# A change to a kernel

A Trainium2 kernel in raw Bass. Each change is traced through the code before it is run; then its result is given, and at the end why.

## The inputs

From the reference program:

~~~python
D_MODEL = 1024
BATCH = 1
SEQ = 512
DEPTH = 2
DEC_BATCH = 8
DEC_SEQ = 8
PAST_LEN = 2048
PAGE_SIZE = 128
N_EVEN = (DEPTH + 1) // 2
N_ODD = DEPTH // 2
ALPHA = (2 * DEPTH) ** 0.25
BETA = (8 * DEPTH) ** -0.25
LN_EPS = 1e-5
RMS_EPS = 1e-6
F32 = jnp.float32
A_WIDTH = D_MODEL // 2
POOL_WINDOWS = (2, 4, 8, 16)
A_GROUPS = len(POOL_WINDOWS)
A_GROUP_DIM = A_WIDTH // A_GROUPS
POOL_BUF = max(POOL_WINDOWS) - 1
B_WIDTH = D_MODEL // 2
B_HEADS = 4
B_HEAD_DIM = B_WIDTH // B_HEADS
CHUNK = 128
EVEN_IN = A_WIDTH + 2 * B_WIDTH
C_WIDTH = D_MODEL // 2
C_HEAD_DIM = 64
C_HEADS = C_WIDTH // C_HEAD_DIM
C_DECAY_LORA = 64
C_ICLR_LORA = 64
C_GATE_LORA = 128
C_COLS = 3 * C_WIDTH + C_DECAY_LORA + C_ICLR_LORA + C_GATE_LORA
RWKV_GN_EPS = 64e-5
D_HEADS = 8
D_NOPE = 64
D_ROPE = 32
D_VDIM = 64
Q_LORA = 256
KV_LORA = 128
D_WIDTH = D_HEADS * D_VDIM
D_COLS = Q_LORA + KV_LORA + D_ROPE
ODD_IN = C_COLS + D_COLS
MLA_SCALE = (D_NOPE + D_ROPE) ** -0.5
ROPE_BASE = 10000.0
~~~

The reference program's inputs, by name, type and shape:

~~~text
x_prompt: float32 [1, 512, 1024]
x_sample: float32 [8, 8, 1024]
state_pool_buf: float32 [1, 8, 15, 512]
state_rwkv: float32 [1, 8, 8, 64, 64]
state_shift: float32 [1, 8, 1, 1792]
cache_ckv: float32 [1, 160, 128, 128]
cache_kpe: float32 [1, 160, 128, 32]
page_table: int32 [8, 16]
ln_g: float32 [2, 2, 1024]
ln_b: float32 [2, 2, 1024]
w_in_even: float32 [1, 1024, 1536]
pool_w: float32 [1, 4, 128, 128]
pool_scale: float32 [1, 512]
sgu_ln_g: float32 [1, 512]
sgu_ln_b: float32 [1, 512]
sgu_w: float32 [1, 4, 128, 128]
sgu_b: float32 [1, 4, 128]
w_out_even: float32 [1, 1024, 1024]
w_in_odd: float32 [1, 1024, 2208]
rwkv_mu: float32 [1, 1792]
rwkv_w0: float32 [1, 512]
rwkv_w2: float32 [1, 64, 512]
rwkv_a0: float32 [1, 512]
rwkv_a2: float32 [1, 64, 512]
rwkv_g2: float32 [1, 128, 512]
rwkv_kk: float32 [1, 512]
rwkv_ka: float32 [1, 512]
rwkv_rk: float32 [1, 512]
rwkv_gn_g: float32 [1, 512]
rwkv_gn_b: float32 [1, 512]
mla_gq: float32 [1, 256]
mla_gkv: float32 [1, 128]
mla_wuq: float32 [1, 256, 768]
mla_wuk: float32 [1, 8, 128, 64]
mla_wuv: float32 [1, 8, 128, 64]
w_out_odd: float32 [1, 1024, 1024]
w_router: float32 [1024, 16]
router_bias: float32 [16]
w_gate: float32 [2, 16, 1024, 256]
w_up: float32 [2, 16, 1024, 256]
w_down: float32 [2, 16, 256, 1024]
~~~

## The kernel

This version passes the check below. Parts that the changes do not touch are left out, as marked.

~~~python
from contextlib import ExitStack
import numpy as np
import concourse.bass as bass
from concourse import mybir
ALU = mybir.AluOpType
ACT = mybir.ActivationFunctionType
AX = mybir.AxisListType
F32 = mybir.dt.float32
P = 128
D_MODEL = 1024
KC = D_MODEL // P
SEQ = 512
DEC_B, DEC_T = 8, 8
NS = DEC_B * DEC_T
T = SEQ + NS
ROWS = [P] * (SEQ // P) + [NS]
NT = len(ROWS)
# ... lines 18 to 33 left out
HD = 64
# ... lines 35 to 38 left out
N_EXP, EPG, NG = 16, 4, 4
# ... lines 40 to 44 left out
BIG = 1e30
SLOT = 2048
NSLOT = 5
def constant_table():
# ... lines 49 to 66 left out
    put("future", np.where(t <= i, 0.0, BIG))
# ... lines 68 to 92 left out
    put("unseen", np.where(seen, 0.0, BIG).reshape(P, -1))
# ... lines 94 to 97 left out
    put("iota", np.tile(np.arange(N_EXP) - float(N_EXP), (P, 1)))
# ... lines 99 to 127 left out
    before = lambda *names: [(name, t - 1, 0) for name in names] if t > 0 else []
    after = lambda *names: halves(t + 1, *names)
# ... lines 130 to 137 left out
    before = lambda *names: [(name, t - 1, 0) for name in names]
# ... lines 139 to 174 left out
FRONT = [("o", 0), ("p", 0), ("o", 1), ("mT", 0), ("p", 1), ("rt", 0), ("o", 2), ("mT", 1), ("p", 2), ("rt", 1),
         ("o", 3), ("mT", 2), ("p", 3), ("rt", 2), ("o", 4), ("p", 4), ("mT", 3), ("pos", 0), ("rt", 3),
         ("mT", 4), ("rt", 4), ("pos", 1)]
EARLY = [("o", 0), ("p", 0), ("o", 1), ("p", 1)]
FRONTS = [FRONT, [("mT", 0), ("o", 2), ("rt", 0)] + FRONT[FRONT.index(("mT", 1)):]]
assert sorted(EARLY + FRONTS[1]) == sorted(FRONT)
BATCHES = [(0, 3), (3, NT)]
C_ORDER = [12, 13, 4, 5, 6, 7, 0, 1, 2, 3, 8, 9, 10, 11]
PREPARE_JOBS = {"c": 2, "decay": 1, "iclr": 2, "norm": 2, "dT": 1, "bonus": 2, "cum": 1}
PREPARE = ([("c", 0), ("rms", 0), ("c", 1), ("ranks", 0), ("rope", 0), ("c", 2), ("iclr", 0), ("iclr", 1), ("decay", 0),
            ("latents", 0), ("c", 3), ("iclr", 2), ("iclr", 3), ("decay", 1), ("decay", 2), ("dT", 0), ("dT", 1), ("dT", 2),
            ("c", 4), ("dT", 3), ("dT", 4), ("decay", 3), ("decay", 4), ("key", 0), ("c", 5), ("key", 1), ("c", 6),
            ("norm", 0), ("key", 2), ("c", 7), ("norm", 1), ("key", 3), ("c", 8), ("norm", 2), ("bon", 0), ("bon", 1),
# ... lines 188 to 191 left out
for layer in range(LAYERS):
# ... lines 193 to 218 left out
def job(name, i=0):
    first, n = JOBS[name]
    assert 0 <= i < n, (name, i)
    return first + i
# ... lines 223 to 238 left out
BLOCKS = []
FIRST_EXPERT_BLOCK = []
BLOCK_AT = {}
def block(key, last_job):
    BLOCK_AT[key] = len(BLOCKS)
    BLOCKS.append((key, last_job))
# ... lines 245 to 248 left out
for layer in range(LAYERS):
    if layer == 1:
        for i, n in enumerate((7, 8, 6, 2, 3, 0, 1, 4, 5)):
            block(("oin", n), job(f"c{C_ORDER.index(2 * n + 1)}", 1) if n < 7 else job(f"dtok{NT - 1}"))
            if i % 3 == 2:
                for _ in range(2):
                    block(("scratch", f"{i}{_}"), None)
# ... lines 256 to 266 left out
LOADED = [n for n, (key, _) in enumerate(BLOCKS) if key[0] != "scratch"]
# ... lines 268 to 279 left out
def pack(spec, width, parts):
    out = np.zeros((P, width), np.float32)
# ... lines 282 to 285 left out
def lay_out(i):
    f = lambda name: np.asarray(i[name])
    rep = lambda a: np.broadcast_to(a.reshape(1, -1), (P, a.size))
# ... lines 289 to 368 left out
def program(nc, A, outs):
    ctx = ExitStack()
    with ctx:
# ... lines 372 to 386 left out
        work = sb("work", WORK)
# ... lines 388 to 436 left out
        logits_ready = sem("logits_ready")
        scores_ready = sem("scores_ready")
# ... lines 439 to 485 left out
        def bank(n, *shape):
            b = banks[n % NBANK]
            if not shape:
                return b[:, :]
            m = int(np.prod(shape))
            names = "abcd"[:len(shape)]
            v = b[:, 0:m]
            if len(shape) > 1:
                v = v.rearrange(f"p ({' '.join(names)}) -> p {' '.join(names)}", **dict(zip(names, shape)))
            return v
# ... lines 496 to 500 left out
        def take(eng, n):
            eng.wait_ge(filled[n % NBANK], n // NBANK + 1)
        def give(ins, n):
            ins.then_inc(emptied[n % NBANK], 1)
        def landed(eng, first, count):
            for n in range(max(first, first + count - NBANK), first + count):
                eng.wait_ge(emptied[n % NBANK], n // NBANK + 1)
# ... lines 508 to 526 left out
        def weights(pe, key):
            n = BLOCK_AT[key]
# ... lines 529 to 533 left out
            def step(ins):
                count[0] += 1
                ins.then_inc(s, 1)
                eng.wait_ge(s, count[0])
# ... lines 538 to 573 left out
        for _ in range(8):
# ... lines 575 to 578 left out
        score, biased, t0, t1, sel, gates, logit, both = g_
# ... lines 580 to 582 left out
        gs, gt, gm = (view(work, o + NT * NG * i, NT, NG) for i in range(3))
        o += 3 * NT * NG
        s1 = view(work, o, NT)
# ... lines 586 to 669 left out
        BG, KG = ([heads(2) for _ in range(2)] for _ in range(2))
        m_ = {k: heads() for k in ("M2", "N4", "M4", "XB", "W", "U", "V", "Q")}
        m_["A"], m_["GV"], m_["N2"], m_["XA"] = AG[:, 0], AG[:, 1], NX[:, 0], NX[:, 1]
        of_tile = [{k: heads() for k in ("Nd", "No", "Md", "G2")} for _ in range(2)]
# ... lines 674 to 679 left out
        E, FT, diag = (by_chunk(heads()) for _ in range(3))
# ... lines 681 to 743 left out
        def _(sp):
# ... lines 745 to 757 left out
            while n < len(BLOCKS):
                key = BLOCKS[n][0]
# ... lines 760 to 766 left out
                if key == ("scratch", 0):
# ... lines 768 to 779 left out
                if key[0] in ("w_gu", "w_down") and n - NSLOT >= FIRST_EXPERT_BLOCK[key[1]]:
                    layer = key[1]
# ... lines 782 to 808 left out
        def _(pool):
            def ln_params(k):
                pool.dma_start(lnp[:, :], A["ln"][k].partition_broadcast(P)).then_inc(ln_loaded, 16)
            def pool_mixture(layer):
                pool.wait_ge(rows_cleared, 16)
                pool.wait_ge(early_rows, layer + 1)
                for tile in range(NT):
                    if tile == BATCHES[1][0]:
# ... lines 817 to 835 left out
            def recurrence():
                pool.wait_ge(scaled_ready, 2 * NT)
                for tile in range(NT):
                    r = ROWS[tile]
                    d = of_tile[tile % 2]
                    for half in range(2):
                        one = c("ident64", r).unsqueeze(1).broadcast_to([r, 4, HD])
                        landed(pool, rec("bA", tile, half), 1)
                        pool.tensor_tensor(d["XA"][0:r, half], one, d["Nd"][0:r, half], ALU.subtract).then_inc(x0_ready, 1)
                    take(pool, rec("kA", tile, 1))
                    for a in (beta, kappa):
                        if tile < SAMPLE:
                            at = a[:, :, tok(tile)].rearrange("p j (c t) -> p j c t", c=2)
                            by = dec[:, :, 2 * tile:2 * tile + 2].unsqueeze(3).broadcast_to([P, 4, 2, CH])
                        else:
                            at = a[:, :, tok(tile)].rearrange("p j (b t) -> p j b t", b=DEC_B)
                            by = decS.unsqueeze(3).broadcast_to([P, 4, DEC_B, DEC_T])
                        pool.tensor_tensor(at, at, by, ALU.mult).then_inc(decayed, 1)
                    if tile < SAMPLE:
                        if tile > 0:
                            landed(pool, rec("EQ", tile - 1, 0), 2)
                        one = c("ident64").unsqueeze(1).unsqueeze(1).broadcast_to([P, 4, 2, HD])
                        by = dec[:, :, 2 * tile:2 * tile + 2].unsqueeze(3).broadcast_to([P, 4, 2, HD])
                        pool.tensor_tensor(diag, one, by, ALU.mult).then_inc(diag_ready, 1)
                    else:
# ... lines 861 to 867 left out
                        by = decS.unsqueeze(3).broadcast_to([P, 4, DEC_B, HD])
# ... lines 869 to 893 left out
            pool.dma_start(xrows[0:N_EXP * P].rearrange("(e p) d -> p e d", p=P), zero.unsqueeze(1).broadcast_to([P, N_EXP, D_MODEL]))\
# ... lines 895 to 918 left out
            kpe_of = kpeT[64:96, 0:SEQ].unsqueeze(1).broadcast_to([D_ROPE, 4, SEQ])
# ... lines 920 to 950 left out
        def _(pe):
# ... lines 952 to 969 left out
            def mixture(layer):
                L = f"{layer}."
                def router_logits(tile):
                    n = job(f"{L}rt{tile}")
# ... lines 974 to 981 left out
                def rows_before(batch):
                    n = job(f"{L}pos{batch}")
                    pos = bank(n, 3, N_EXP)
                    pe.wait_ge(counted, 2 * layer + batch + 1)
                    claim(pe, n)
                    at = work[:, both_at + N_EXP * 3 * batch:both_at + N_EXP * 3 * batch + 3 * N_EXP]
# ... lines 988 to 990 left out
                for kind, at in FRONTS[layer]:
# ... lines 992 to 999 left out
                    elif kind == "rt":
# ... lines 1001 to 1434 left out
            def attention(name, at):
# ... lines 1436 to 1513 left out
                    for b in range(DEC_B):
                        i = pe.matmul(bank(n, 4, NS)[rows[b % 2], b // 2, :], qlatS[:, b].rearrange("p h t -> p (h t)"),
                                      ckvT[:, SEQ:T], start=True, stop=True)
                    done(i, n)
                    claim(pe, n + 1)
                    for b in range(DEC_B):
                        i = pe.matmul(bank(n + 1, 4, NS)[rows[b % 2], b // 2, :], qpeS[0:32, b].rearrange("p h t -> p (h t)"),
                                      kpeT[0:32, SEQ:T], start=True, stop=True, tile_position=(0, HD * (b % 2)))
                    done(i, n + 1)
                elif name == "Sb":
                    for b in (2 * at, 2 * at + 1):
                        pe.wait_ge(keys_loaded[b % NPGB], 16 * (b // NPGB + 1))
                    for half in range(2):
                        for g in (2 * half, 2 * half + 1):
                            claim(pe, n + g)
                            for s, b in enumerate((2 * at, 2 * at + 1)):
                                pe.matmul(bank(n + g)[rows[s], :], qlatS[:, b].rearrange("p h t -> p (h t)"),
                                          kt[b % NPGB][:, 4 * g:4 * g + 4, :], start=True, stop=False)
                        for g in (2 * half, 2 * half + 1):
                            of = slice(32 * g, 32 * g + 32)
                            for s, b in enumerate((2 * at, 2 * at + 1)):
                                i = pe.matmul(bank(n + g)[rows[s], :], qpeS[of, b].rearrange("p h t -> p (h t)"),
                                              kr[b % NPGB][of, :], start=False, stop=True, tile_position=(32 * g, HD * s))
                            done(i, n + g)
                elif name == "Tb":
                    before = job(f"Sb{at}")
                    landed(pe, before, 4)
                    for g in range(5):
                        claim(pe, n + g)
                        for k in range(4 if g < 4 else 0):
                            i = pe.transpose(bank(n + g, 4, P)[:, k, :], sS[:, g, P * k:P * k + P], ident)
                        if g == 4:
                            i = pe.transpose(bank(n + g)[0:NS, 0:P], sOwn, ident)
                        done(i, n + g)
                elif name == "Ob":
                    landed(pe, job(f"Tb{at}"), 5)
                    for b in (2 * at, 2 * at + 1):
                        pe.wait_ge(values_loaded[b % NPGB], 16 * (b // NPGB + 1))
                    claim(pe, n)
                    for k in range(NPG):
                        for s, b in enumerate((2 * at, 2 * at + 1)):
                            pe.matmul(bank(n)[rows[s], 0:P], pTs[:, k, rows[s]], kv[b % NPGB][:, k, :],
                                      start=(k == 0), stop=False)
                    for s in range(2):
                        i = pe.matmul(bank(n)[rows[s], 0:P], pTo[0:NS, rows[s]], ckv[0:NS, NT - 1, :], start=False, stop=True)
                    done(i, n)
                elif name == "oT":
                    landed(pe, job(f"Ob{at}"), 1)
                    claim(pe, n)
                    done(pe.transpose(bank(n)[:, 0:P], oS, ident), n)
                elif name == "1.o":
                    for u in range(N_UNIT if at == 0 else 0):
                        landed(pe, job(f"O{u}"), 1)
                    half_output(1, 0, at)
                elif name == "1.p":
                    half_output(1, 1, at)
                elif name == "ydS":
                    for k in range(DEC_B // 2):
                        landed(pe, job(f"oT{k}"), 1)
                    claim(pe, n)
                    for h in range(NH):
                        i = pe.matmul(bank(n)[rows[h % 2], NS * (h // 2):NS * (h // 2) + NS], wuv[:, HD * h:HD * h + HD],
                                      oTs[:, h].rearrange("p b t -> p (b t)"), start=True, stop=True)
                    done(i, n)
                else:
                    assert False, name
            if LAYERS > 1:
                odd()
                mixture(1)
        @block.scalar
        def _(act):
            step = stepper(act, act_step)
            def copy_xT(name, tile):
                for g in range(2):
                    n = job(name, g)
                    take(act, n)
                    give(act.copy(xT[:, 4 * g:4 * g + 4, tok(tile)], bank(n, 4, P)[:, :, 0:ROWS[tile]]), n)
            def norm(k, tile):
                r = ROWS[tile]
                act.wait_ge(ln_var, NT * k + tile + 1)
# ... lines 1594 to 1601 stand in the diff
                    if (layer, tile) != (1, 0):
                        norm(2 * layer, tile)
                    if tile == 3:
                        router_scores(layer, 0)
                    copy_xT(f"{L}mT{tile}", tile)
                router_scores(layer, 1)
                act.wait_ge(ln_done, (2 * layer + 1) * NT)
                for tile in range(NT):
                    r = ROWS[tile]
                    act.activation(acc[0:r, tile, :], x[0:r, tile, :], ACT.Copy, scale=ALPHA).then_inc(acc_and_gates, 1)
                flag = is_crowded(act, layer)
                with act.If(flag > 0):
                    act.wait_ge(scattered[layer], 32 * NT)
                    for e in range(N_EXP):
                        for m in range(2):
                            for s, (a, nn) in enumerate(SPLITS):
                                n = job(f"{L}e{e}", 4 * m + 2 * s)
                                take(act, n)
                                give(act.activation(hg[:, e % 2, m, a:a + nn], bank(n)[:, 0:nn], ACT.Silu), n)
                    if layer == LAYERS - 1:
                        for tile in range(NT):
                            norm(2 * layer + 1, tile)
                with act.Else():
                    def load_rows(e):
                        act.dma_start(xg[:, e % NXG, :], xrows[P * e:P * e + P, :]).then_inc(xg_loaded[layer][e % NXG], 16)
                    def store_rows(e):
                        landed(act, ejob(layer, e, "D0"), 2)
                        act.dma_start(yrows[P * e:P * e + P, :], yS[:, e % NYS, :]).then_inc(y_stored[layer][e % NYS], 16)
                    act.wait_ge(scattered[layer], 32 * NT)
                    for e in range(NXG):
                        load_rows(e)
                    if layer == LAYERS - 1:
                        act.wait_ge(acc_and_gates, NT * LAYERS)
                        for tile in range(1, NT):
                            r = ROWS[tile]
                            for k in range(2):
                                act.activation(gate_matrix[0:r, tile - 1, k, 0:r], ident[0:r, 0:r], ACT.Copy,
                                               scale=gate2[0:r, tile, k:k + 1]).then_inc(acc_and_gates, 1)
                    for e in range(-1, N_EXP + 1):
                        if e + 1 < N_EXP:
                            n = ejob(layer, e + 1, "T0")
                            take(act, n)
                            give(act.copy(xgT[:, (e + 1) % 2, 0:4, :], bank(n, 4, P)), n)
                        if e > 0:
                            n = ejob(layer, e - 1, "HT")
                            take(act, n)
                            give(act.copy(hTS[:, (e - 1) % 2, :, :], bank(n, 2, P)), n)
                        if 0 <= e < N_EXP:
                            n = ejob(layer, e, "GU")
                            take(act, n)
                            if e > 0:
                                landed(act, ejob(layer, e - 1, "GU"), 1)
                            act.activation(hgS, bank(n)[:, 0:D_EXP], ACT.Silu).then_inc(silu_done[layer], 1)
                            if e + NXG < N_EXP:
                                take(act, ejob(layer, e, "T1"))
                                load_rows(e + NXG)
                            if e > 1:
                                store_rows(e - 2)
                        if e > 0:
                            n = ejob(layer, e - 1, "D0")
                            if e == N_EXP:
                                store_rows(N_EXP - 2)
                            if e - 1 >= NYS:
                                act.wait_ge(y_stored[layer][(e - 1) % NYS], 16 * ((e - 1) // NYS))
                            take(act, n)
                            give(act.copy(yS[:, (e - 1) % NYS, 0:512], bank(n)), n)
                    store_rows(N_EXP - 1)
                    if layer == LAYERS - 1:
                        for tile in range(NT):
                            norm(2 * layer + 1, tile)
            def gate(m):
                for s, (a, nn) in enumerate(HALVES):
                    n = au_job(m, s)
                    take(act, n)
                    give(act.activation(uT[:, m - 4, a:a + nn], bank(n)[:, 0:nn], ACT.Gelu), n)
            def pool_group(g):
                for s, (a, nn) in enumerate(SPLITS):
                    n = job(f"pool{g}", s)
                    take(act, n)
                    give(act.activation(cat[:, g, a:a + nn], bank(n)[:, 0:nn], ACT.Copy, scale=pscale[:, g:g + 1]), n)
# ... lines 1682 to 1714 left out
            def prepare(name, at):
# ... lines 1716 to 1729 left out
                elif name == "decay":
                    r = ROWS[at]
                    landed(act, n, 1)
                    act.activation(ld[at][0:r, :], ld[at][0:r, :], ACT.Sigmoid).then_inc(ld_ready, 1)
                elif name == "iclr":
                    for s, (a, nn) in enumerate(SPLITS):
                        take(act, n + s)
                        give(act.activation(beta[:, at, a:a + nn], bank(n + s)[:, 0:nn], ACT.Sigmoid, bias=a0[:, at:at + 1]),
# ... lines 1738 to 1748 left out
                elif name == "cum":
# ... lines 1750 to 1752 left out
                    if i == 0:
                        act.activation(xs[:, 13, :], xs[:, 13, :], ACT.Sigmoid).then_inc(act_step, 1)
# ... lines 1755 to 1853 left out
                    for g in range(4):
                        give(act.activation(sS[:, g, :], bank(n + g), ACT.Exp, scale=-1.0, bias=peakS,
                                            accum_out=sum5[:, g:g + 1]), n + g)
                elif name == "Tb":
                    if at > 0:
                        take(act, job(f"Ob{at - 1}"))
                    for g in (0, 2, 4):
                        take(act, n + g)
                        if g < 4:
                            give(act.copy(pTs[:, 4 * g:4 * g + 4, :], bank(n + g, 4, P)), n + g)
                        else:
                            give(act.copy(pTo[0:NS], bank(n + g)[0:NS, 0:P]), n + g)
                elif name == "scale":
                    norm(2, at)
                elif name == "oT":
                    take(act, n)
                    for s in range(2):
                        i = act.copy(oTs[:, :, 2 * at + s, :], ofpair(n)[:, s])
                    give(i, n)
            if LAYERS > 1:
                odd()
                mixture(1)
        @block.vector
        def _(dve):
            step = stepper(dve, dve_step)
            def row_stats(k, tile):
                r = ROWS[tile]
                for half in range(2):
                    i = dve.bn_stats(bn6[0:r, tile, half, :], acc[0:r, tile, 512 * half:512 * half + 512])
                step(i)
                step(dve.bn_aggr(mv[0:r, tile, :], bn6[0:r, tile, :, :]))
                dve.tensor_scalar(rstd[0:r, tile:tile + 1], mv[0:r, tile, 1:2], LN_EPS, None, ALU.add).then_inc(ln_var, 1)
            def sum_stats(tile):
                r = ROWS[tile]
                for half in range(2):
                    n = sum_job(tile, half)
                    take(dve, n)
                    i = dve.bn_stats(bn6[0:r, tile, half, :], bank(n)[0:r, :])
                step(i)
                step(dve.bn_aggr(mv[0:r, tile, :], bn6[0:r, tile, :, :]))
                dve.tensor_scalar(rstd[0:r, tile:tile + 1], mv[0:r, tile, 1:2], LN_EPS, None, ALU.add).then_inc(ln_var, 1)
            def center(k, tile):
                r = ROWS[tile]
                dve.wait_ge(ln_loaded, 16 * (k + 1))
                step(dve.scalar_tensor_tensor(x[0:r, tile, :], acc[0:r, tile, :], mv[0:r, tile, 0:1], lnp[0:r, 0:D_MODEL],
                                              ALU.subtract, ALU.mult))
            def center_sum(tile):
                r = ROWS[tile]
                dve.wait_ge(ln_loaded, 16 * 2 * LAYERS)
                for half in range(2):
                    cols = slice(512 * half, 512 * half + 512)
                    i = dve.scalar_tensor_tensor(x[0:r, tile, cols], bank(sum_job(tile, half))[0:r, :], mv[0:r, tile, 0:1],
                                                 lnp[0:r, cols], ALU.subtract, ALU.mult)
                step(i)
            def affine(k, tile):
                r = ROWS[tile]
                one = slice(tile, tile + 1)
                dve.wait_ge(ln_std, NT * k + tile + 1)
                step(dve.reciprocal(rstd[0:r, one], rstd[0:r, one]))
                for half, ready in enumerate((ln_left, ln_done)):
                    cols = slice(512 * half, 512 * half + 512)
                    dve.scalar_tensor_tensor(x[0:r, tile, cols], x[0:r, tile, cols], rstd[0:r, one],
                                             lnp[0:r, D_MODEL + 512 * half:D_MODEL + 512 * half + 512],
                                             ALU.mult, ALU.add).then_inc(ready, 1)
            def add_output(layer, half, tile):
                r = ROWS[tile]
                n = job(f"{layer}.{'op'[half]}{tile}")
                take(dve, n)
                cols = slice(512 * half, 512 * half + 512)
                give(dve.scalar_tensor_tensor(acc[0:r, tile, cols], x[0:r, tile, cols], ALPHA, bank(n)[0:r, :],
                                              ALU.mult, ALU.add), n)
            def norm_output(layer, tile):
                k = 2 * layer
                if (layer, tile) == (1, 0):
                    return
                for half in range(2):
                    if layer == 0 or ("op"[half], tile) not in EARLY:
                        add_output(layer, half, tile)
                for half in range(2):
                    landed(dve, job(f"{layer}.{'op'[half]}{tile}"), 1)
# ... lines 1934 to 1953 stand in the diff
            def route(layer, batch):
                a, b = BATCHES[batch]
                nt = b - a
# ... lines 1957 to 1965 stand in the diff
                both_of = of(t1)[:, :, 0:2 * NG]
                dve.tensor_tensor(hi, pair[:, :, :, 0], pair[:, :, :, 1], ALU.max)
                step(dve.tensor_tensor(both_of, pair[:, :, :, 0], pair[:, :, :, 1], ALU.add))
                hi2 = hi.rearrange("p t (g q) -> p t g q", q=2)
                sum2 = both_of.rearrange("p t (g q) -> p t g q", q=2)
# ... lines 1971 to 1979 stand in the diff
                dve.tensor_tensor(of(both), of(sel), of(t1), ALU.add).then_inc(sel_ready, 1)
                dve.wait_ge(sel_ready, 2 * layer + batch + 1)
                if batch == 0:
                    dve.tensor_copy(earlier[:, 1, :], both[:, 0, :])
                    dve.tensor_tensor(earlier[:, 2, :], both[:, 0, :], both[:, 1, :], ALU.add).then_inc(counted, 1)
                else:
                    dve.tensor_tensor(earlier[:, 1, :], earlier[:, 0, :], both[:, 3, :], ALU.add)
                    dve.tensor_tensor(earlier[NS:P, 2, :], earlier[NS:P, 0, :], both[NS:P, 3, :], ALU.add)
                    step(dve.tensor_tensor(earlier[0:NS, 2, :], earlier[0:NS, 0, :], both[0:NS, 3, :], ALU.add))
                    dve.tensor_tensor(earlier[0:NS, 2, :], earlier[0:NS, 2, :], both[0:NS, 4, :], ALU.add).then_inc(counted, 1)
                step(dve.tensor_tensor(of(gates), of(both), of(score), ALU.mult))
                step(dve.tensor_reduce(s2[:, a:b], of(gates), AX.X, ALU.add))
                step(dve.reciprocal(s2[:, a:b], s2[:, a:b]))
                step(dve.tensor_tensor(of(gates), of(gates), s2[:, a:b].unsqueeze(2).broadcast_to([P, nt, N_EXP]), ALU.mult))
            def assign(layer, batch):
                a, b = BATCHES[batch]
                nt = b - a
                of = lambda v: v[:, a:b]
                n = job(f"{layer}.pos{batch}")
                take(dve, n)
                pos = bank(n, 3, N_EXP)
                base = c("rowbase")
                if batch == 0:
                    give(dve.tensor_tensor(of(t0), pos, base.unsqueeze(1).broadcast_to([P, nt, N_EXP]), ALU.add), n)
                else:
                    dve.tensor_tensor(t0[:, 3], pos[:, 0], base, ALU.add)
                    dve.tensor_tensor(t0[0:NS, 4], pos[0:NS, 1], base[0:NS], ALU.add)
                    give(dve.tensor_reduce(s1[:, 0:1], pos[:, 2], AX.X, ALU.max), n)
                landed(dve, n, 1)
                for k, one in enumerate((sel, t1)):
                    dve.tensor_tensor(of(biased), of(one), of(t0), ALU.mult)
                    step(dve.tensor_tensor(of(one), of(one), of(gates), ALU.mult))
                    dve.tensor_reduce(row[:, a:b, k], of(biased), AX.X, ALU.add)
                    step(dve.tensor_reduce(gate2[:, a:b, k], of(one), AX.X, ALU.add))
                i = dve.tensor_copy(rowi[:, 2 * a:2 * b], row[:, a:b].rearrange("p t k -> p (t k)"))
                if batch == 0:
                    i.then_inc(early_rows, 1)
                    step(dve.tensor_tensor(earlier[:, 0, :], earlier[:, 2, :], both[:, 2, :], ALU.add))
                else:
                    step(dve.tensor_scalar(s1[:, 0:1], s1[:, 0:1], float(P), None, ALU.is_gt))
                    dve.tensor_copy(crowded[0:1, 0:1], s1[0:1, 0:1]).then_inc(rows_ready, 1)
            def mixture(layer):
# ... lines 2022 to 2028 stand in the diff
                norm_output(layer, 2)
                copy_logits(layer, 1)
                norm_output(layer, 3)
# ... lines 2032 to 2040 stand in the diff
                flag = is_crowded(dve, layer)
                steps_before = step.count[0]
                with dve.If(flag > 0):
                    for e in range(N_EXP):
                        for m in range(2):
                            for s, (a, nn) in enumerate(SPLITS):
                                n = job(f"{L}e{e}", 4 * m + 2 * s)
                                landed(dve, n, 1)
                                take(dve, n + 1)
                                give(dve.tensor_tensor(hT[:, e % 2, m, a:a + nn], hg[:, e % 2, m, a:a + nn],
                                                       bank(n + 1)[:, 0:nn], ALU.mult), n + 1)
                        for half in range(2):
                            for tile in range(NT):
                                r = ROWS[tile]
                                n = job(f"{L}e{e}", 8 + NT * half + tile)
                                take(dve, n)
                                cols = slice(512 * half, 512 * half + 512)
                                give(dve.scalar_tensor_tensor(acc[0:r, tile, cols], bank(n)[0:r, :], gates[0:r, tile, e:e + 1],
                                                              acc[0:r, tile, cols], ALU.mult, ALU.add), n)
                    landed_all(dve, f"{L}e{N_EXP - 1}")
                    dve.sem_inc(combined, 2 * NT)
                    for tile in range(NT):
                        row_stats(2 * layer + 1, tile)
                        center(2 * layer + 1, tile)
                        affine(2 * layer + 1, tile)
                steps_after = step.count[0]
                step.count[0] = steps_before
                with dve.Else():
                    for e in range(-1, N_EXP + 1):
                        if e + 1 < N_EXP:
                            n = ejob(layer, e + 1, "T1")
                            take(dve, n)
                            give(dve.tensor_copy(xgT[:, (e + 1) % 2, 4:8, :], bank(n, 4, P)), n)
                        if 0 <= e < N_EXP:
                            n = ejob(layer, e, "GU")
                            dve.wait_ge(silu_done[layer], e + 1)
                            give(dve.tensor_tensor(hS[:, e % 2, :], hgS, bank(n)[:, D_EXP:], ALU.mult), n)
                        if e > 0:
                            n = ejob(layer, e - 1, "D1")
                            if e - 1 >= NYS:
                                dve.wait_ge(y_stored[layer][(e - 1) % NYS], 16 * ((e - 1) // NYS))
                            take(dve, n)
                            give(dve.tensor_copy(yS[:, (e - 1) % NYS, 512:], bank(n)), n)
                    landed(dve, ejob(layer, N_EXP - 1, "D1") - NBANK + 1, NBANK)
                    if layer < LAYERS - 1:
                        skipped = (N_EXP * (8 + 2 * NT) - N_EXP * len(SPARSE)) // NBANK
                        for b in range(NBANK):
                            dve.sem_inc(filled[b], skipped)
                            dve.sem_inc(emptied[b], skipped)
                    for s in range(NSLOT):
                        first = FIRST_EXPERT_BLOCK[layer]
                        dve.sem_inc(slot_loaded[s], 16 * sum(1 for j in range(NSLOT, 3 * N_EXP) if (first + j) % NSLOT == s))
                    def add_row(tile, k):
                        r = ROWS[tile]
                        if k == 0:
                            dve.wait_ge(gathered[layer][tile], 32)
                        dve.scalar_tensor_tensor(acc[0:r, tile, :], yg[0:r, tile, k, :], gate2[0:r, tile, k:k + 1],
                                                 acc[0:r, tile, :], ALU.mult, ALU.add).then_inc(combined, 1)
                        dve.wait_ge(combined, 2 * NT * layer + 2 * tile + k + 1)
                    for tile in range(NT):
                        if layer < LAYERS - 1 or tile == 0:
                            add_row(tile, 0)
                            add_row(tile, 1)
                            row_stats(2 * layer + 1, tile)
                            center(2 * layer + 1, tile)
                        else:
                            sum_stats(tile)
                            center_sum(tile)
                        affine(2 * layer + 1, tile)
                assert step.count[0] == steps_after
            dve.memset(aP[:, :, 0:16], 0.0)
            dve.memset(stat[:, :], 0.0)
            dve.memset(vmv, 0.0)
            dve.memset(zero, 0.0)
            step(dve.memset(acc_t[:, :], 0.0))
            dve.memset(aS[:, :, :, 0:1], 0.0).then_inc(cleared, 1)
            dve.wait_ge(buf_loaded, 16)
            dve.wait_ge(cleared, 1)
            dve.tensor_copy(aS[:, :, :, 0:POOL_BUF], bufT).then_inc(buf_in_place, 1)
            dve.wait_ge(buf_in_place, 1)
# ... lines 2121 to 2130 left out
            def pool_windows(g):
                w = WINDOWS[g]
                landed(dve, au_job(g, 0), 2)
                for s, (src, tmp) in enumerate(((aP, sumP), (aS, sumS))):
                    cur = src[:, g]
                    own = cur
                    width = cur.shape[-1]
                    for lev in range(g + 1):
# ... lines 2139 to 2141 left out
                        if s == 0:
                            step(dve.tensor_tensor(new[:, lo:], cur[:, lo:], cur[:, lo - sh:width - sh], ALU.add))
                        else:
                            step(dve.tensor_tensor(new[:, :, lo:], cur[:, :, lo:], cur[:, :, lo - sh:width - sh], ALU.add))
# ... lines 2146 to 2183 left out
            step(dve.tensor_tensor(WT, WT, c("triu").unsqueeze(1).broadcast_to([P, HB, P]), ALU.mult))
            dve.tensor_tensor(WTs[0:NS], WTs[0:NS], c("triu", NS)[:, 0:NS].unsqueeze(1).broadcast_to([NS, HB, NS]),
# ... lines 2186 to 2223 left out
            def prepare(name, at, begin, tail):
# ... lines 2225 to 2284 left out
                elif name == "key":
# ... lines 2286 to 2326 left out
            def recurrence(name, tile, half):
                r, prompt = ROWS[tile], tile < SAMPLE
                d = of_tile[tile % 2]
                mask = lambda k: c(("m" if prompt else "s") + k, r).unsqueeze(1).broadcast_to([r, 4, HD])
# ... lines 2331 to 2412 left out
                elif name == "select":
                    landed(dve, rec("tokV", tile), 1)
                    landed(dve, rec("pt", tile), 1)
                    own = c("ofbatch").unsqueeze(2).broadcast_to([P, DEC_B, HD])
                    for h in range(NH):
                        dve.tensor_tensor(own_of[h], pv[:, h % 2, h // 2, :].unsqueeze(1).broadcast_to([P, DEC_B, HD]), own,
# ... lines 2419 to 2426 left out
            def attention(name, at):
# ... lines 2428 to 2451 left out
                elif name == "S":
                    for hh in range(2):
                        w = 2 * (at % 2) + hh
                        first = BIG
# ... lines 2456 to 2539 left out
~~~

## The check

Each version is built for the chip and then run in the instruction-level simulator with its race detector on. The run must end, and the outputs must be finite and agree with the reference within bounds. A version can fail by a data race, a semaphore race, a deadlock, NaN or inf, wrong values, a read of memory that it has not written, or a refusal by the build. The simulator fills memory that was never written with NaN and refuses most reads of bytes that still belong to an earlier tile.

## Change 1, to the kernel above

~~~diff
--- before.py
+++ after.py
@@ -1594,8 +1594,15 @@
                 act.activation(rstd[0:r, tile:tile + 1], rstd[0:r, tile:tile + 1], ACT.Sqrt).then_inc(ln_std, 1)
             def router_scores(layer, batch):
                 a, b = BATCHES[batch]
-                act.wait_ge(logits_ready, 2 * layer + batch + 1)
-                act.activation(score[:, a:b, :], logit[:, a:b, :], ACT.Sigmoid).then_inc(scores_ready, 1)
+                if batch == 0:
+                    act.wait_ge(logits_ready, layer + 1)
+                    act.activation(score[:, a:b, :], logit[:, a:b, :], ACT.Sigmoid).then_inc(scores_ready, 1)
+                else:
+                    for tile in range(a, b):
+                        r = ROWS[tile]
+                        n = job(f"{layer}.rt{tile}")
+                        take(act, n)
+                        give(act.activation(score[0:r, tile, :], bank(n)[0:r, 0:N_EXP], ACT.Sigmoid), n)
             def mixture(layer):
                 L = f"{layer}."
                 for tile in range(NT):
@@ -1934,20 +1941,20 @@
                 row_stats(k, tile)
                 center(k, tile)
                 affine(k, tile)
-            def first_of(out, key, top, a, b, width):
+            def first_of(out, key, top, a, b, width, op=ALU.is_equal):
                 nt = b - a
                 step(dve.tensor_reduce(top, key, AX.X, ALU.max))
                 step(dve.tensor_tensor(out, key, top.unsqueeze(2).broadcast_to([P, nt, width]), ALU.is_equal))
                 iota = c("iota")[:, 0:width].unsqueeze(1).broadcast_to([P, nt, width])
                 step(dve.tensor_tensor(out, out, iota, ALU.mult))
                 step(dve.tensor_reduce(top, out, AX.X, ALU.min))
-                step(dve.tensor_tensor(out, iota, top.unsqueeze(2).broadcast_to([P, nt, width]), ALU.is_equal))
+                step(dve.tensor_tensor(out, iota, top.unsqueeze(2).broadcast_to([P, nt, width]), op))
             def copy_logits(layer, tile):
                 r = ROWS[tile]
                 n = job(f"{layer}.rt{tile}")
                 take(dve, n)
                 give(dve.tensor_copy(logit[0:r, tile, :], bank(n)[0:r, 0:N_EXP]), n)
-                if tile + 1 in (b for _, b in BATCHES):
+                if tile + 1 == BATCHES[0][1]:
                     landed(dve, n, 1)
                     step(dve.memset(s2[:, 0:1], 0.0))
                     dve.memset(s2[:, 0:1], 0.0).then_inc(logits_ready, 1)
@@ -1957,9 +1964,12 @@
                 of = lambda v: v[:, a:b]
                 wide = lambda v: v.unsqueeze(3).broadcast_to([P, nt, NG, EPG])
                 v4 = lambda v: v[:, a:b].rearrange("p t (g e) -> p t g e", g=NG)
-                dve.wait_ge(scores_ready, 2 * layer + batch + 1)
                 if batch == 0:
+                    dve.wait_ge(scores_ready, layer + 1)
                     dve.wait_ge(router_loaded, 32)
+                else:
+                    for tile in range(a, b):
+                        landed(dve, job(f"{layer}.rt{tile}"), 1)
                 step(dve.tensor_tensor(of(biased), of(score), rbias.unsqueeze(1).broadcast_to([P, nt, N_EXP]), ALU.add))
                 pair = of(biased).rearrange("p t (q e) -> p t q e", e=2)
                 hi = of(t0)[:, :, 0:2 * NG]
@@ -1971,9 +1981,12 @@
                 dve.tensor_tensor(of(gs), hi2[:, :, :, 0], hi2[:, :, :, 1], ALU.add)
                 step(dve.tensor_tensor(of(gt), sum2[:, :, :, 0], sum2[:, :, :, 1], ALU.max))
                 step(dve.tensor_tensor(of(gs), of(gs), of(gt), ALU.max))
-                first_of(of(gm), of(gs), s1[:, a:b], a, b, NG)
-                step(dve.tensor_scalar(of(gt), of(gm), 2 * BIG, -BIG, ALU.mult, ALU.add))
-                step(dve.tensor_tensor(v4(t0), v4(biased), wide(of(gt)), ALU.min))
+                first_of(of(gm), of(gs), s1[:, a:b], a, b, NG, ALU.not_equal)
+                for t in range(a, b):
+                    one = lambda v: v[:, t].rearrange("p (g e) -> p g e", g=NG)
+                    i = dve.scalar_tensor_tensor(one(t0), gm[:, t].unsqueeze(2).broadcast_to([P, NG, EPG]), -BIG, one(biased),
+                                                 ALU.mult, ALU.add)
+                step(i)
                 first_of(of(sel), of(t0), s1[:, a:b], a, b, N_EXP)
                 step(dve.scalar_tensor_tensor(of(t0), of(sel), -2 * BIG, of(t0), ALU.mult, ALU.add))
                 first_of(of(t1), of(t0), s1[:, a:b], a, b, N_EXP)
@@ -2022,7 +2035,8 @@
                 L = f"{layer}."
                 dve.memset(nobody, 0.0)
                 dve.memset(earlier[:, 0, :], 0.0)
-                step(dve.memset(logit[:, NT - 1, :], 0.0))
+                dve.memset(biased[:, NT - 1, :], 0.0)
+                step(dve.memset(score[:, NT - 1, :], 0.0))
                 norm_output(layer, 0)
                 norm_output(layer, 1)
                 copy_logits(layer, 0)
@@ -2032,9 +2046,7 @@
                 copy_logits(layer, 2)
                 route(layer, 0)
                 norm_output(layer, 4)
-                copy_logits(layer, 3)
                 assign(layer, 0)
-                copy_logits(layer, 4)
                 route(layer, 1)
                 assign(layer, 1)
                 dve.wait_ge(acc_and_gates, NT * (layer + 1))
~~~

### Trace

**Step 1. The hunks in order.**
- `router_scores`: batch 0 keeps `logits_ready`/`scores_ready`, with thresholds of `layer + 1`. Batch 1 loops over tiles 3 and 4, reads PSUM banks `rt3` and `rt4` on ACT, writes `score[0:r, tile, :]` and gives the banks.
- `first_of`: gains `op`, used only in its last comparison.
- `copy_logits`: signals `logits_ready` only when `tile + 1 == 3`.
- `route`, waits: batch 0 waits for `scores_ready`; batch 1 waits for `emptied` of `rt3` and `rt4`.
- `route`, mask: `gm` becomes 1 for unchosen groups, and a per-tile `scalar_tensor_tensor` writes `t0`. `gt` is no longer used as the mask.
- `mixture` start: the memset of `logit[:, 4, :]` becomes memsets of `biased[:, 4, :]` and `score[:, 4, :]`, all 0.0.
- `mixture` order: `copy_logits` of tiles 3 and 4 is removed.

**Step 2. Semaphore counts.** Does any threshold still expect two increments per layer? Calls remain for `copy_logits` tiles 0, 1 and 2, and only tile 2 meets `tile + 1 == BATCHES[0][1]`. So `logits_ready` reaches 1 in layer 0 and 2 in layer 1. ACT waits for `layer + 1`, which is 1 and then 2. `scores_ready` gets one increment per layer, and DVE waits for 1 and then 2. Each wait has one possible producer. `sel_ready` and `counted` keep two per layer, since `route` still runs twice.

**Step 3. Bank handover for `rt3` and `rt4`.** ACT runs `take(act, n)`, which waits for `filled`, then `give(act.activation(...), n)`, which raises `emptied` on completion of the read. DVE then runs `landed(dve, job(f"{layer}.rt{tile}"), 1)`, waiting for `emptied[n % NBANK] >= n // NBANK + 1`. That increment sits on the instruction that wrote `score`, so it covers both the bank and the score bytes. Each job is given once, because the DVE copies of these two tiles are gone. ScalarE may read PSUM, and the output is SBUF, so the operands are legal. The two engines do not touch the same bank for these jobs.

**Step 4. Can the new order deadlock?** The tail of `FRONT` is `("o", 4), ("p", 4), ("mT", 3), ("pos", 0), ("rt", 3), ("mT", 4), ("rt", 4), ("pos", 1)`.
- At tile 3, ACT runs `router_scores(layer, 0)`. It needs `rt2`, which needs the earlier `mT2` copy.
- DVE then runs `route(layer, 0)`, raises `counted`, and PE can issue `pos0`.
- DVE `norm_output(layer, 4)` exchanges `ln_var` and `ln_std` with ACT's tile 4, after ACT copies `mT3`, which PE issued before `pos0`.
- `assign(layer, 0)` frees `pos0`. PE goes on to `rt3`, `mT4` and `rt4`.
- ACT copies `mT4`, then takes `rt3` and `rt4` with no further DVE wait.
- DVE `route(layer, 1)` follows and releases `pos1`.

There is no cycle in the printed lines. The claim code and the value of `NBANK` are left out, but `rt3` is held across only a few later jobs.

**Step 5. Memset of `score` against ACT's write.** Could the memset land after ACT writes `score[0:64, 4]`? `step(dve.memset(score[:, NT - 1, :], 0.0))` waits for completion before `norm_output(layer, 0)`. ACT's write needs `rt4`, which needs the tile 4 norm, made by DVE after that wait. In layer 1 the last DVE reads of layer 0's `score` are followed by steps, and ACT's layer 0 write was waited for by `landed`. The order is established. Whether the region of `work` under `score` and `biased` has another live user at this point depends on omitted allocation lines.

**Step 6. Is `op=ALU.not_equal` right?** The final comparison of `first_of` gives 0 for the first maximal group and 1 for the other three. The new instruction forms `gm * -BIG + biased`. The chosen group gets 0 + `biased`; each other group gets -1e30, as `min(biased, -BIG)` gave before. The two later calls keep `is_equal`. For each tile, `one(t0)`, the broadcast of `gm[:, t]` and `one(biased)` are all [128, 4, 4]. `gm` was completed by the step inside `first_of`, and the earlier use of `t0` as `hi` ended before a step. Batch 1 makes two instructions and `step(i)` waits on the last in DVE's FIFO queue. The mask holds.

**Step 7. Padding rows of tile 4.** `ROWS[4]` is 64, so ACT writes `score[0:64, 4]` only. What do rows 64 to 127 hold? They hold the memset, 0.0. In the kernel before the change, `logit` was 0.0 there and the Sigmoid ran over all 128 rows of `score[:, a:b, :]`, giving 0.5.

Following the zero through `route(layer, 1)`, where `of` takes all 128 partitions:
- `biased` = 0 + `rbias`, which is finite. The memset of `biased` is overwritten here.
- `sel` and `t1` each pick one expert, and `both` holds two ones.
- `of(gates)` = `both * score` = 0 for all 16 experts.
- `tensor_reduce(s2[:, a:b], of(gates), AX.X, ALU.add)` gives `s2[64:128, 4]` = 0. Before the change this was 0.5 + 0.5 = 1.
- `step(dve.reciprocal(s2[:, a:b], s2[:, a:b]))` computes 1/0 = inf.
- `of(gates)` times the broadcast `s2` is 0 * inf = NaN.

Does a later line repair it? None lies between the reduce and the reciprocal. The reciprocal covers both columns on every partition. This happens on every run, first in layer 0.

**Step 8. Reach of the NaN.** In `assign(layer, 1)`, `of(one) * of(gates)` spreads NaN to `sel` or `t1`, and its reduction to `gate2[64:128, 4]`. The row numbers come from `one * t0`, formed before `one` is overwritten, so they do not take the NaN. Consumers shown use `gates[0:r, ...]` and `gate2[0:r, ...]` with r = 64. The valid outputs therefore seem untouched; the non-finite values stand in intermediates that the chip computes and reads again.

**Step 9. Weighing.** Waits, bank handover and mask arithmetic close on printed lines, and order does so but for the left-out claim code and `NBANK`. The one fault is certain on every schedule: zero scores in the padding rows make the gate sum zero, so its reciprocal is inf and the product NaN. The remaining doubt is whether non-finite values confined to padding rows stop the run, since no printed output reads them. The aliasing of `work` is unseen and ranks below. The forecast is a failure by inf or NaN on the way, at the reciprocal of `s2` in batch 1 of layer 0.

Verdict before the run: it produces NaN or inf (chance of passing: 27 in 100).

### Result

The version produced NaN or inf.

~~~text
NonfiniteError: work has 1024 nonfinite elements, 25%
~~~

## Trying a fix

Step 7 found this fault. The 1024 elements in `work` match 64 padding rows times 16 experts, 25% of batch 1's [128, 2, 16] operand. The padding needs a nonzero score; 0.5 in the memset restores the former Sigmoid value.

~~~diff
--- before.py
+++ after.py
@@ -2037,5 +2037,5 @@
                 dve.memset(earlier[:, 0, :], 0.0)
                 dve.memset(biased[:, NT - 1, :], 0.0)
-                step(dve.memset(score[:, NT - 1, :], 0.0))
+                step(dve.memset(score[:, NT - 1, :], 0.5))
                 norm_output(layer, 0)
                 norm_output(layer, 1)
~~~

With 0.5 in rows 64 to 127 of tile 4, the two chosen gates sum to 1, the reciprocal is 1 and every product is finite. ACT still overwrites rows 0 to 63 after the stepped memset, and no count or size changes. The remaining risk is a fault the stop hid: likely aliasing in `work`, or a race at the banks now read by ACT. A pass is likely. Chance of passing: 87 in 100.

The patched version passed the check.

The run confirms that 0.5 in the padding rows ends the non-finite values; the patched version was not run on a chip. The patch cures the arithmetic and gives up nothing: the new handover and mask stay, and no wait is added. It shows no more than this check about `work` and the banks, where the forecast guessed at left-out lines. The memset of `biased` stays, though `route` overwrites those rows.

## Why change 1 failed

The rule is plain arithmetic: a row normalised by the reciprocal of its sum stays finite only if that sum is nonzero, even where the row is padding, and the check counts padding too. Before the change the Sigmoid over all 128 rows of a zeroed `logit` supplied that.

On a chip (not run) the printed consumers after `assign` read only `gates[0:r` and `gate2[0:r`, and `both` stays finite, so likely only the checker objects. Some readers are left out.

The trace in hindsight. The trace's forecast of a failure was right, and step 7 decided it.

The inf does arise where step 9 says, but step 9 is likely wrong on where the run is stopped, "at the reciprocal of `s2`": that output has 64 bad elements of 256, while the message's count fits the product that uses it. Step 8 is loose in "spreads NaN to `sel` or `t1`": the loop covers `(sel, t1)`, and all 16 gates are NaN, so both become NaN.

Step 4 rested on the left-out claim code and `NBANK`, and step 5 on left-out allocation in `work`. The result settles step 9's doubt: non-finite padding rows do stop the run. The patched version keeps the bank handover and the mask of steps 3 and 6, and it passed.

To carry over. When a change narrows a write to the valid rows and fills the padding by memset, carry the fill value through every full-partition operation that follows, above all a reciprocal of a sum; a fill that is harmless before a Sigmoid can be harmful after it.
